# A change to a kernel

A Trainium2 kernel in Tile. Each change is traced through the code before it is run; then its result is given, and at the end why.

## The inputs

From the reference program:

~~~python
D_MODEL = 1024
BATCH = 1
SEQ = 256
DEPTH = 1
CHUNK = 64
Q_BLOCK = 128
SSD_INNER = D_MODEL // 2
SSD_HEAD_DIM = 64
SSD_HEADS = SSD_INNER // SSD_HEAD_DIM
SSD_GROUPS = 2
SSD_STATE = 128
SSD_CONV = 4
SSD_BC = SSD_GROUPS * SSD_STATE
XBC_DIM = SSD_INNER + 2 * SSD_BC
MLA_V = 64
MLA_HEADS = (D_MODEL - SSD_INNER) // MLA_V
MLA_NOPE = 64
MLA_ROPE = 32
Q_LORA = 384
KV_LORA = 256
ROPE_BASE = 10000.0
MIX_WIDTH = SSD_INNER + MLA_HEADS * MLA_V
OFF_Z = 0
OFF_XBC = OFF_Z + SSD_INNER
OFF_DT = OFF_XBC + XBC_DIM
OFF_QA = OFF_DT + SSD_HEADS
OFF_KVA = OFF_QA + Q_LORA
OFF_KR = OFF_KVA + KV_LORA
IN_COLS = OFF_KR + MLA_ROPE
N_EXPERTS = 32
TOP_K = 4
D_FF_EXPERT = 1024
SWIGLU_LIMIT = 7.0
SWIGLU_ALPHA = 1.702
MOE_BLOCK = 256
NORM_EPS = 1e-6
MAX_STREAM_OFFSET = 16384
kernel_name = 'hybrid_ssd_mla_moe_stream_block'
~~~

The reference program's inputs, by name, type and shape:

~~~text
x: float32 [1, 256, 1024]
c: float32 [1, 1024]
positions: int32 [1, 256]
w_ada: float32 [1, 1024, 6144]
b_ada: float32 [1, 6144]
pre_mix_norm: float32 [1, 1024]
w_in: float32 [1, 1024, 2216]
conv_w: float32 [1, 4, 1024]
conv_b: float32 [1, 1024]
dt_bias: float32 [1, 8]
a_log: float32 [1, 8]
d_skip: float32 [1, 8]
ssd_norm: float32 [1, 512]
q_a_norm: float32 [1, 384]
w_q_up: float32 [1, 384, 768]
kv_a_norm: float32 [1, 256]
w_kv_up: float32 [1, 256, 1024]
mla_norm: float32 [1, 512]
w_out: float32 [1, 1024, 1024]
post_mix_norm: float32 [1, 1024]
pre_ffn_norm: float32 [1, 1024]
w_router: float32 [1, 1024, 32]
b_router: float32 [1, 32]
w_gate_up: float32 [1, 32, 1024, 2048]
b_gate_up: float32 [1, 32, 2048]
w_down: float32 [1, 32, 1024, 1024]
b_down: float32 [1, 32, 1024]
post_ffn_norm: float32 [1, 1024]
~~~

## The kernel

This version passes the check below. Parts that the changes do not touch are left out, as marked.

~~~python
import math
from contextlib import ExitStack
import numpy as np
import concourse.bass as bass
import concourse.tile as tile
from concourse import mybir
F32 = mybir.dt.float32
F32R = mybir.dt.float32r
BF = mybir.dt.bfloat16
I32 = mybir.dt.int32
U32 = mybir.dt.uint32
AF = mybir.ActivationFunctionType
OP = mybir.AluOpType
AX = mybir.AxisListType
PSUM = bass.MemoryType.PSUM
D = 1024
S = 256
P = 128
TT = S // P
KT = D // P
# ... lines 21 to 23 left out
FF = 1024
FT = FF // P
CAP = 64
OV = 32
EPS = 1e-6
# ... lines 29 to 37 left out
def constants():
    c = np.zeros((P, IDW + CEND), np.float32)
    i = np.arange(P)
    same = (i[:, None] // CHUNK) == (i[None, :] // CHUNK)
# ... lines 42 to 48 left out
    c[:, CIO : CIO + CAP] = 1.0 + np.arange(CAP)[None, :]
# ... lines 50 to 56 left out
RING = 7
PAIRS = (("w0", "w1"), ("w2", "w3"), ("w4", "w5"), ("w6", "x0"), ("f2", "f3"), ("f4", "f5"), ("f0", "f6"), ("f7", "f8"), ("v1", "v3"))
HALF = {t: (i, j) for i, p in enumerate(PAIRS) for j, t in enumerate(p)}
class Stream:
    def __init__(self, alloc, tags):
        self.alloc, self.free, self.todo, self.held = alloc, list(tags), [], {}
        self.idle, self.pairs, self.want_small = {"x0"}, [], 0
    def want(self, name, load, pair=False):
        self.want_small += not pair
        self.todo.append((name, load, pair))
# ... lines 67 to 95 left out
    def done(self, name):
        self.add(self.held.pop(name)[1])
    def add(self, *tags):
        for t in tags:
            if isinstance(t, int):
                self.pairs.append(t)
            elif self.want_small and t[0] == "w":
# ... lines 103 to 106 left out
def body(ctx, tc, a, out, ne=NE):
    nc = tc.nc
    V, A, G, T, SP = nc.vector, nc.scalar, nc.gpsimd, nc.tensor, nc.sync
    sb = ctx.enter_context(tc.tile_pool(name="sb", bufs=1))
    whole = {}
    def tl(shape, name, tag=None, dt=F32):
        tag = tag or name
        if tag not in HALF:
            return sb.tile(shape, dt, tag=tag, name=name)
        i, j = HALF[tag]
        if i not in whole:
            whole[i] = pair(i, "".join(PAIRS[i]))
        return part_of(whole[i], j, shape)
# ... lines 120 to 129 left out
        return sb.tile([P, 4096], F32, tag=f"pair{tag}", name=name) if isinstance(tag, int) else tl([P, 2048], name, tag)
    idf = tl([P, IDW], "ident")
    A.dma_start(idf, a["cst"][:, 0:IDW])
    ident, freq = idf[:, :P], idf[:, P:]
    early = tl([E_END, P], "early")
    SP.dma_start(early[E_C : E_C + 8, :], a["c"].rearrange("b (k q) -> (b k) q", q=P))
    SP.dma_start(early[E_PM : E_PM + 8, :], a["pre_mix_norm"].rearrange("l (k q) -> (l k) q", q=P))
    SP.dma_start(early[E_B1 : E_B1 + 16, :], a["b_ada"][:, 0:2048].rearrange("l (k q) -> (l k) q", q=P))
# ... lines 138 to 140 left out
    x = tl([P, TT, D], "x")
    for t in range(TT):
        SP.dma_start(x[:, t, :], a["x"].rearrange("b (t p) d -> p (b t) d", p=P)[:, t, :])
# ... lines 144 to 151 left out
    wr = v2[:, 1792:2048].rearrange("p (k e) -> p k e", k=KT)
    bgr = tl([P, 4, P], "bgr")
    g1b = tl([P, D], "g1b")
    small = []
    def side(dst, src):
        small.append((dst, src))
    def rows(r, src, n):
        side(prm[r : r + n, :], src.rearrange("l (k q) -> (l k) q", q=P))
# ... lines 160 to 162 left out
    for r, src, n in ((0, a["b_ada"][:, 3072:5120], 8), (8, a["pre_ffn_norm"], 4)):
        side(prm2[r : r + n, :], src.rearrange("l (k q) -> (l k) q", q=2 * P))
# ... lines 165 to 168 left out
    for j, n in enumerate(("dt_bias", "a_log", "d_skip")):
        side(hd[:, j, :], a[n].to_broadcast([P, NH]))
    for j, o in enumerate((2048, 2560, 5120, 5632)):
        side(badd[32 * j : 32 * j + 1, :], a["b_ada"][:, o : o + 512])
    side(brt, a["b_router"].to_broadcast([P, NE]))
    side(wr.rearrange("p (j r) e -> p j (r e)", r=2), a["w_router"].rearrange("l (j p r) e -> p (l j) (r e)", p=P, r=2))
    side(bgr.rearrange("p r q -> p (r q)"), a["b_gate_up"].rearrange("l e (m q) -> (l e m) q", q=4 * P))
    side(g1b, a["post_mix_norm"].to_broadcast([P, D]))
    st_ = Stream(buffer, [f"w{j}" for j in range(RING)])
# ... lines 178 to 183 left out
    w_gu = a["w_gate_up"].rearrange("l e (j p r) c -> (l e) p j (r c)", p=P, r=2)
    w_dn = a["w_down"].rearrange("l e (j p r) c -> (l e) p j r c", p=P, r=4)
    def ld(view, src):
        def f(t):
            SP.dma_start(view(t), src)
        return f
    def want_mod(h, ks):
        for k0 in ks:
            def f(t, k0=k0):
                tv = t.rearrange("p (k s c) -> p k s c", k=2, s=2)
                for s in range(2):
                    SP.dma_start(tv[:, :, s, :], w_adh[:, k0 : k0 + 2, s, h, :])
            st_.want(f"mod{h}{k0}", f)
# ... lines 197 to 204 left out
    def ld_nat(k0):
        def f(t):
            tv = natv(t)
            SP.dma_start(tv[:, :, 0:392], w_in[:, k0 : k0 + 2, 1536:1928])
            SP.dma_start(tv[:, :, 392:424], w_in[:, k0 : k0 + 2, 2184:2216])
            SP.dma_start(tv[:, :, 424:680], w_in[:, k0 : k0 + 2, 1928:2184])
        return f
    def some(n):
        for _ in range(min(n, len(small))):
            dst, src = small.pop(0)
            def f(dst=dst, src=src):
                tc.keep_in_program_order(SP.dma_start(dst, src))
            st_.side(f)
    want_mod(0, (0, 2, 4, 6))
    for q in range(4):
        st_.want(f"xbc{2 * q}", ld(halves, w_in[:, 2 * q : 2 * q + 2, 512:1536]))
        if q < 2:
            want_mod(1, (4 * q,))
        st_.want(f"nat{2 * q}", ld_nat(2 * q))
        if q < 2:
            want_mod(1, (4 * q + 2,))
    some(8)
    for k0 in range(0, KT, 4):
        st_.want(f"z{k0}", ld(zv, w_in[:, k0 : k0 + 4, 0:512]))
    wq1 = v3[:, 0:768]
    side(wq1, w_q[:, 2, :])
    small.insert(0, small.pop())
    st_.want("wq0", ld(qv, w_q[:, 0:2, :]))
    some(4)
    st_.want("wkv", ld(halves, w_kv))
    some(2)
    def want_wo(*ks):
        for k0 in ks:
            st_.want(f"wo{k0}", ld(halves, w_out[:, k0 : k0 + 2, :]))
    for r in (1, 2):
        want_wo(*{2: (4, 6)}.get(r, ()))
        for k in range(KT):
            st_.want(f"ada{r}{k}", ld(lambda t: t, w_ada[:, k, 2048 * r : 2048 * r + 2048]))
            some(1)
# ... lines 244 to 272 stand in the diff
    onesb = tl([P, P], "onesb", dt=BF)
    V.memset(onesb, 1.0)
    epsc = tl([P, 1], "epsc")
    V.memset(epsc, EPS)
    epsw = tl([P, 1], "epsw")
    halfpi = tl([P, 1], "halfpi")
    V.memset(halfpi, math.pi / 2)
    scr = tl([P, 512], "scr", dt=BF)
    prT = tl([P, P], "prT")
    biasT = tl([P, 4 * P], "biasT")
    gate = tl([P, TT, NE], "gate")
    rkp = tl([P, TT, NE], "rkp")
    cnt = tl([1, NE], "cnt", dt=I32)
    md2 = tl([P, 2, KT], "md2")
    def d_of(q):
        return slice(256 * (q // 2) + q % 2, 256 * (q // 2) + 256, 2)
    def col(r):
        return prT[:, r : r + 1]
    def rstd_of(ss, n, width, name, r=None):
        m = tl([P, n], name + "m")
        A.activation(m, ss, AF.Sqrt, bias=epsc, scale=1.0 / width)
# ... lines 294 to 297 left out
    with ExitStack() as fc:
        ps = fc.enter_context(tc.tile_pool(name="ps", bufs=1, space=PSUM))
        turn = {}
        def bank(name, tag="A"):
            return ps.tile([P, 512], F32, tag=tag, name=name, bufs={"A": 4, "B": 2, "Z": 2}[tag])
        def two(shape, name):
            turn[name] = 1 - turn.get(name, 1)
            return tl(shape, name, f"{name}{turn[name]}")
        flip = [0]
        def evac(dst, src, eng=None):
# ... lines 308 to 310 left out
            if eng == "v":
                V.tensor_copy(dst, src)
            else:
                A.copy(dst, src)
        def transpose_rows(src, nk, evac_fn, tag, first=0):
            for k0 in range(first, nk, 2):
                b = bank("tr", tag)
                bv = b.rearrange("p (k t q) -> p k t q", k=2, t=TT)
                n = min(2, nk - k0)
                for k in range(n):
                    for t in range(TT):
                        T.transpose(bv[:, k, t, :], src[:, t, (k0 + k) * P : (k0 + k + 1) * P], ident)
                evac_fn(k0, n, b)
        pt = bank("pt", "B")
        T.transpose(pt[:, :E_END], early, ident[:E_END, :E_END])
        prE = tl([P, E_END], "prE")
        V.tensor_copy(prE, pt[:, :E_END])
        cact = tl([P, KT], "cact")
        A.activation(cact, prE[:, E_C : E_C + KT], AF.Silu)
        crep = v2[:, 1536:1792].rearrange("p (k e) -> p k e", k=KT)
        V.tensor_copy(crep, cact[:, :, None].to_broadcast([P, KT, 32]))
# ... lines 332 to 339 left out
        V.tensor_scalar(kk, kk, MAGIC, None, op0=OP.subtract)
        rest = 2 * math.pi
        for j, bits in enumerate((7, 9, 11, 24)):
            if j < 3:
                q = 2.0 ** (math.floor(math.log2(rest)) - bits + 1)
                cj = math.floor(rest / q) * q
            else:
                cj = float(np.float32(rest))
            rest -= cj
            V.scalar_tensor_tensor(ang, kk, -cj, ang, op0=OP.mult, op1=OP.add)
        V.tensor_scalar(ang, ang, 0.5, None, op0=OP.mult)
# ... lines 351 to 354 left out
        A.activation(ch_, ang, AF.Sin, bias=halfpi, scale=-1.0)
        cos = tl([P, TT, 16], "cos")
        sin = tl([P, TT, 16], "sin")
        V.scalar_tensor_tensor(sin, sh_, 2.0, ch_, op0=OP.mult, op1=OP.mult)
        V.scalar_tensor_tensor(cos, sh_, -2.0, sh_, op0=OP.mult, op1=OP.mult)
        V.tensor_scalar(cos, cos, 1.0, None, op0=OP.add)
        ssx = tl([P, TT], "ssx")
        xn = tl([P, TT, D], "xn", "f0")
        for t in range(TT):
            A.activation(xn[:, t, :], x[:, t, :], AF.Square, accum_out=ssx[:, t : t + 1])
        rx = rstd_of(ssx, TT, D, "rx")
        for t in range(TT):
            A.activation(xn[:, t, :], x[:, t, :], AF.Copy, scale=rx[:, t : t + 1])
        hT = tl([P, KT, S], "hT", "f1")
        hThl = pair(4, "hThl", F32R)
        hTh, hTl = (part_of(hThl, j, [P, KT, S]) for j in range(2))
        transpose_rows(xn, KT, lambda k0, n, b: evac(hT[:, k0 : k0 + n, :].rearrange("p k s -> p (k s)"), b[:, : n * S], "a"), "A")
        def split(w, i, n=2048, eng=V, parts=1, heng=A, own=None):
# ... lines 373 to 375 left out
            for i in range(parts):
                sl = slice(i * n // parts, (i + 1) * n // parts)
                if heng is A:
                    A.copy(hi[:, sl], w[:, sl])
                else:
                    tc.keep_in_program_order(heng.tensor_copy(hi[:, sl], w[:, sl]))
                eng.tensor_tensor(lo[:, sl], w[:, sl], hi[:, sl], op=OP.subtract)
# ... lines 383 to 387 left out
        a1 = tl([P, KT], "a1")
# ... lines 389 to 396 left out
        def mod_sum(h):
            b = bank("mo", "Z")
            for k0 in range(0, KT, 2):
                w = st_.take(f"mod{h}{k0}").rearrange("p (k s c) -> p k s c", k=2, s=2)
                for k in range(2):
                    for s in range(2):
                        o = 64 * k + 32 * s
                        T.matmul(b[o : o + 32, :], crep[:, k0 + k, :], w[:, k, s, :], start=k0 == 0, stop=k0 == KT - 2)
                st_.done(f"mod{h}{k0}")
            sums[h] = two([P, 512], "md")
            A.copy(sums[h], b)
        def mod_use(h):
            for j in range(4):
                T.matmul(mc[:, 8 * h + 2 * j : 8 * h + 2 * j + 2], sums[h][:, j * P : (j + 1) * P], sel, start=h + j == 0, stop=True,
                         skip_group_check=True)
            half = two([P, 2, 4], "mh")
            ksl = slice(4 * h, 4 * h + 4)
# ... lines 414 to 416 left out
            for j in range(4):
                k = 4 * h + j
                A.activation(hTh[:, k, :], hT[:, k, :], AF.Identity, bias=half[:, 0, j : j + 1], scale=a1[:, k : k + 1])
# ... lines 420 to 423 left out
        def split_xbc(q):
            w = [halves(v) for v in split(st_.take(f"xbc{2 * q}"), 5 + q % 2, parts=2)]
            st_.done(f"xbc{2 * q}")
            return w
        def in_xbc(q, w):
            k0 = 2 * q
            for k in (0, 1):
                for ct in range(8):
                    mm3(pa[ct // 2][:, ct % 2, :], [v[:, k, ct * P : (ct + 1) * P] for v in w], (hTh[:, k0 + k, :], hTl[:, k0 + k, :]),
                        k0 + k == 0 and ct % 2 == 0, k0 + k == KT - 1, skip_group_check=True)
        def split_nat(q):
            w = [natv(v) for v in split(st_.take(f"nat{2 * q}"), 7, 1360, eng=G)]
            st_.done(f"nat{2 * q}")
            return w
        def in_nat(q, w):
            k0 = 2 * q
            for k in (0, 1):
                for t in range(TT):
                    h = [v[:, k0 + k, t * P : (t + 1) * P] for v in (hTh, hTl)]
                    mm3(pn[t][:, :424], h, [v[:, k, 0:424] for v in w], k0 + k == 0 and t == 1, k0 + k == KT - 1, skip_group_check=True)
                    mm3(pn[2][:, t * 256 : t * 256 + 256], h, [v[:, k, 424:680] for v in w], k0 + k + t == 0, k0 + k == KT - 1,
                        skip_group_check=True)
# ... lines 446 to 462 left out
        T.transpose(pt[:, :R_END], prm[:R_END, :], ident[:R_END, :R_END])
        for r in range(2):
            T.transpose(pt[:, R_END + 12 * r : R_END + 12 * r + 12], prm2[:, r::2], ident[:12, :12])
# ... lines 466 to 470 left out
        for t in range(TT):
            V.tensor_copy(qkn[:, t, :QL], pn[t][:, 8 : 8 + QL])
            A.copy(qkn[:, t, QL:], pn[2][:, t * 256 : t * 256 + 256])
        ssq = tl([P, 2 * TT], "ssq")
        dtk = tl([P, TT, 40], "dtk")
        for t in range(TT):
            A.activation(scr[:, :QL], qkn[:, t, :QL], AF.Square, accum_out=ssq[:, t : t + 1])
            A.activation(scr[:, :KVL], qkn[:, t, QL:], AF.Square, accum_out=ssq[:, TT + t : TT + t + 1])
            V.tensor_copy(dtk[:, t, 0:8], pn[t][:, 0:8])
            V.tensor_copy(dtk[:, t, 8:40], pn[t][:, 392:424])
        ordered = tc.manual_schedule(engines={mybir.EngineType.PE})
        ordered.__enter__()
        qkT = part_of(qk, 1, [P, 5, S])
        def ev_gain(k0, n, b):
            for k in range(n):
                r = R_QA + k0 + k
                A.activation(qkT[:, k0 + k, :], b[:, k * S : (k + 1) * S], AF.Copy, scale=col(r))
# ... lines 488 to 490 left out
        def gate_in(k0):
            zc = zv(st_.take(f"z{k0 - k0 % 4}"))[:, k0 % 4 : k0 % 4 + 2, :]
# ... lines 493 to 495 left out
            A.copy(zt[:, 0], zc)
            G.tensor_tensor(zt[:, 1], zc, zt[:, 0], op=OP.subtract)
            if k0 % 4 == 2:
                st_.done(f"z{k0 - 2}")
            for k in range(2):
                for t in range(TT):
                    mm3(pz[t], [v[:, k0 + k, t * P : (t + 1) * P] for v in (hTh, hTl)], [zt[:, j, k, :] for j in range(2)], k0 + k == 0, k0 + k == KT - 1)
            if k0 == KT - 2:
# ... lines 504 to 506 left out
        def rope(dst, src, t, n, cos, sin):
            cb = cos[:, t, None, :].to_broadcast([P, n, 16])
            sb_ = sin[:, t, None, :].to_broadcast([P, n, 16])
            ts_ = [two([P, 4, 16], f"ro{m}_")[:, :n, :] for m in range(1, 5)]
# ... lines 511 to 516 left out
        def q_up(t, h):
# ... lines 518 to 522 left out
            bv = b[:, :384].rearrange("p (h c) -> p h c", h=4)
# ... lines 524 to 528 left out
        def kv_up(t, h):
# ... lines 530 to 533 left out
            bv = b.rearrange("p (h c) -> p h c", h=4)
# ... lines 535 to 539 left out
        ms = []
# ... lines 541 to 543 left out
        def weighed(k):
            w = st_.take(f"ada1{k}")
            for h in range(2):
                sl = slice(1024 * h, 1024 * h + 1024)
# ... lines 548 to 555 left out
        def ada(n=1):
            for _ in range(min(n, len(rows_left))):
# ... lines 558 to 560 left out
                done = (r, k) in ((1, 0), (2, KT - 1))
# ... lines 562 to 647 left out
        def qk_tr(h0):
            for src, dst in ((qn, qT), (kn, kT)):
                b = bank("qkt")
                bv = b.rearrange("p (h t q) -> p h t q", h=2, t=TT)
# ... lines 652 to 657 left out
        on = onx[:, 0:1024].rearrange("p (t c) -> p t c", t=TT)
# ... lines 659 to 661 left out
        at, prs = [], {}
        def score(i):
# ... lines 664 to 666 left out
            bv = b.rearrange("p (h k) -> p h k", h=per)
# ... lines 668 to 672 left out
            pr = two([P, 512], "pr")
            for h in range(per):
                A.activation(pr[:, h * kl : (h + 1) * kl], bv[:, h, :], AF.Exp, bias=mx[:, h : h + 1], scale=SCALE,
                             accum_out=den[:, t, h0 + h : h0 + h + 1])
            prs[i] = pr
        def turn_p(i):
            pr, tb = prs[i], at[3]
# ... lines 680 to 721 left out
        bn = tl([P, TT, 256], "bn")
# ... lines 723 to 725 left out
        def xc_tr(ct):
            b = bank("xt", "B")
            bv = b.rearrange("p (t c q) -> p t c q", t=TT, c=2)
# ... lines 729 to 740 left out
        def cb():
            b = bank("cb", "B")
            for t in range(TT):
                for g in range(2):
                    ts_ = slice(t * P, (t + 1) * P)
# ... lines 746 to 748 left out
        def state(c):
# ... lines 750 to 755 left out
            bv = heads(b)
# ... lines 757 to 777 left out
        def decay(t, h0):
            md = (two([P, 512], "md") if t == 0 else onx[:, 1024 + 128 * h0 : 1536 + 128 * h0]).rearrange("p (h l) -> p h l", h=4)
            b = bank("rr", "B")
            bv = b.rearrange("p (h l) -> p h l", h=4)
# ... lines 782 to 800 left out
        def ev_mix(off, r):
            def f(k0, n, b):
                for k in range(n):
                    h, bk = mixh[:, off + k0 + k, :], b[:, k * S : (k + 1) * S]
                    A.activation(h, bk, AF.Copy, scale=col(r + k0 + k))
# ... lines 806 to 808 left out
        def part(k, i, own=None):
            wo[k] = [halves(v) for v in split(st_.take(f"wo{k}"), i, parts=4, eng=G, heng=G if k >= 4 else A, own=own)]
            st_.done(f"wo{k}")
        def proj(t, h, ks):
            for k in ks:
                mm3(pm[2 * t + h], [v[:, k, t * P : (t + 1) * P] for v in (mixh, mixl)],
                    [v[:, k % 2, h * 512 : h * 512 + 512] for v in wo[k - k % 2]], k == 4, k == 3)
        tiles = [(t, h) for t in range(TT) for h in range(2)]
        def spread(dst, r, j):
            for h in range(2):
                b = bank("bc", "Z")
                T.matmul(b, ones[32 * (j + h) : 32 * (j + h) + 1, :], ms[r][32 * (j + h) : 32 * (j + h) + 1, :], start=True, stop=True)
                V.tensor_tensor(dst[:, h * 512 : h * 512 + 512], b, dst[:, h * 512 : h * 512 + 512], op=OP.mult)
        s2, a2 = md2[:, 0, :], md2[:, 1, :]
        wra = tl([P, KT, NE], "wra")
        def columns():
            b2 = prT[:, R_B2 : R_B2 + 16].rearrange("p (r h q) -> p r h q", r=2, h=2)
            for r in range(2):
                b = bank("mt2", "Z")
                for q in range(4):
                    T.transpose(b[:, q * P : (q + 1) * P], ms[r][:, d_of(q)], ident)
                bv = b.rearrange("p (q j m) -> p j q m", q=4, j=4)[:, 2 - 2 * r : 4 - 2 * r, :, 0]
                V.tensor_tensor(md2[:, r, :].rearrange("p (h q) -> p h q", h=2), bv, b2[:, r], op=OP.add)
            V.scalar_tensor_tensor(a2, a2, 1.0, prT[:, R_PF : R_PF + KT], op0=OP.add, op1=OP.mult)
            V.tensor_tensor(wra, wr, a2[:, :, None].to_broadcast([P, KT, NE]), op=OP.mult)
        def shift_logits():
            sw = tl([P, KT, NE], "sw", "prm")
            V.tensor_tensor(sw, wr, s2[:, :, None].to_broadcast([P, KT, NE]), op=OP.mult)
# ... lines 837 to 839 left out
            T.matmul(b[:, :NE], ones, sr, start=True, stop=True)
            V.tensor_tensor(brt, b[:, :NE], brt, op=OP.add)
        def bias_columns():
            pt = bank("pt", "B")
            bq = bgr.rearrange("p r q -> p (r q)")
            for r in range(4):
                T.transpose(pt[:, r * P : (r + 1) * P], bq[:, r::4], ident)
            evac(biasT.rearrange("p (n r) -> p r n", r=4), pt.rearrange("p (r n) -> p r n", r=4))
        def half_logits(src, h, tag, eng):
            b = bank("x2t", "B")
            for q in range(4):
                T.transpose(b[:, q * P : (q + 1) * P], src[:, h * 512 : h * 512 + 512][:, d_of(q)], ident)
# ... lines 852 to 857 left out
        def warm(n):
            b = bank("warm", "B")
            for _ in range(n):
                T.matmul(b, onesb, scr, start=True, stop=True)
# ... lines 862 to 936 left out
        part(0, 6, "f1")
# ... lines 938 to 948 left out
        spread(g1b, 0, 0)
# ... lines 950 to 955 left out
        st_.add(5)
# ... lines 957 to 966 left out
        def rstd2(ss, r):
            V.tensor_scalar(ss[:, 0:1], ss[:, 0:1], 1.0 / D, EPS, op0=OP.mult, op1=OP.add)
            A.activation(r, ss[:, 1:2], AF.Sqrt, bias=ss[:, 0:1], scale=1.0 / D)
            V.reciprocal(r, r)
        def mixed(t, h):
            sl = slice(h * 512, h * 512 + 512)
            A.activation(scr, pm[2 * t + h], AF.Square, accum_out=ssm[:, t, h : h + 1])
            V.tensor_tensor(pgs[t][:, sl], pm[2 * t + h], g1b[:, sl], op=OP.mult)
        def residual(t):
            rm = tl([P, 1], f"rm{t}")
            rstd2(ssm[:, t, :], rm)
            for h in range(2):
                sl = slice(h * 512, h * 512 + 512)
                V.scalar_tensor_tensor(x[:, t, sl], pgs[t][:, sl], rm, x[:, t, sl], op0=OP.mult, op1=OP.add)
                A.activation(scr, x[:, t, sl], AF.Square, accum_out=ss2[:, t, h : h + 1])
# ... lines 982 to 984 left out
        def chosen(t):
# ... lines 986 to 988 left out
            V.tensor_tensor(eq[:, t], cst[:, CE : CE + NE, None].to_broadcast([P, NE, 4]), ixf[:, t, None, :].to_broadcast([P, NE, 4]), op=OP.is_equal)
            with nc.allow_low_precision(reason="zeros and ones"):
# ... lines 991 to 1003 left out
        st_.add(4, 6, 7)
# ... lines 1005 to 1011 left out
        use = [half_logits(x[:, 1, :], h, f"pr{h}", "va"[h]) for h in range(2)]
# ... lines 1013 to 1015 left out
        st_.add(8)
        logits(1)
        chosen(1)
        warm(6)
        rank(1)
        pc_ = bank("ct")
        for t in range(TT):
            T.matmul(pc_[0:1, 0:NE], onesb[:, 0:1], mskb[:, t, :], start=t == 0, stop=t == TT - 1)
        tc.keep_in_program_order(V.tensor_copy(cnt, pc_[0:1, 0:NE]))
    mp = ctx.enter_context(tc.tile_pool(name="mp", bufs=1, space=PSUM))
    acc = tl([P, TT, D], "acc", "f1")
    iota = cst[:, CIO : CIO + CAP]
    def gather(e):
        oh = tl([P, TT, CAP], "oh", f"oh{e % 2}")
        for t in range(TT):
            V.tensor_scalar(oh[:, t, :], iota, rkp[:, t, e : e + 1], r2[:, t : t + 1], op0=OP.is_equal, op1=OP.mult)
        pg = mp.tile([P, 512], F32, tag="sm", name="pg")
        for t in range(TT):
            for h in range(2):
                T.matmul(pg[64 * h : 64 * h + 64, :], oh[:, t, :], x[:, t, h * 512 : h * 512 + 512], start=t == 0, stop=t == TT - 1)
# ... lines 1036 to 1056 stand in the diff
        A.copy(gs[0], gu[0])
        copy(gs[1], gu[1])
# ... lines 1059 to 1089 stand in the diff
        for f in range(FT):
            for g in range(2):
                ch = g ^ swap
                T.matmul(py[64 * g : 64 * g + 64, :], ac[:, f, :], wd(f, ch),
                         start=f == 0, stop=f == FT - 1)
        return py
    def keep_down(e, py):
        if e % 2 == 0:
            comb[0] = tl([P, 512], "cm0", "pv2")
            comb[1] = tl([P, 512], "cm1", "bn")
        A.copy(comb[e & 1][0:64, :], py[0:64, :])
        V.tensor_copy(comb[(e & 1) ^ 1][64:128, :], py[64:128, :])
    def spread_cols(es):
        go = tl([P, TT, 4, CAP], "go", "pt0")
        for t in range(TT):
            for j, ee in enumerate(es):
                V.tensor_scalar(go[:, t, j, :], iota, rkp[:, t, ee : ee + 1], gate[:, t, ee : ee + 1], op0=OP.is_equal, op1=OP.mult)
        return go
    def spread_mats(go, tag="bgr"):
        pg = mp.tile([P, 2, TT, P], F32, tag="sm", name="pgt")
        for ch in range(2):
            for t in range(TT):
                T.transpose(pg[:, ch, t, :], go[:, t, 2 * ch : 2 * ch + 2, :].rearrange("p j s -> p (j s)"), ident)
        gt = tl([P, 2, TT, P], "gtm", tag)
        A.copy(gt, pg)
        return gt
    bias_left = [(t, ch) for t in range(TT) for ch in range(2)]
    def scatter(lhs, rhs, bias=None, tag="pc", chs=(0, 1), ts=range(TT)):
        for t in ts:
            for ch in chs:
                pc = mp.tile([P, 512], F32, tag=tag, name="pc", bufs=2)
                if bias is not None and (t, ch) == bias_left[0]:
                    T.matmul(pc, bias[:, t, :], end[0:NE, D + ch * 512 : D + ch * 512 + 512], start=True, stop=False)
                T.matmul(pc, lhs(t, ch), rhs(ch), start=bias is None or (t, ch) != bias_left[0], stop=True)
                V.tensor_tensor(acc[:, t, ch * 512 : ch * 512 + 512], acc[:, t, ch * 512 : ch * 512 + 512], pc, op=OP.add)
    def warm(n):
        b = mp.tile([P, 512], F32, tag="tp", name="warm", bufs=2)
        for _ in range(n):
            T.matmul(b, onesb, scr, start=True, stop=True)
    ovs = tl([P, 4, 2, OV], "ovs")
    def ov_up(e, rk, wg, tag):
        ovt = tl([P, TT, 2, P], "ovt", tag)
        io = iota[:, :OV]
        oh = tl([P, TT, OV], "oho")
        go = tl([P, TT, 5, OV], "goo", "md1")
# ... lines 1135 to 1137 left out
        pg = mp.tile([P, 256], F32, tag="sm", name="pgo")
        for t in range(TT):
            for j in range(4):
                T.matmul(pg[OV * j : OV * j + OV, :], oh[:, t, :], x[:, t, j * 256 : j * 256 + 256], start=t == 0, stop=t == TT - 1)
        xg = tl([P, 256], "xgo", "pt1")
        A.copy(xg, pg)
        G.memset(go, 0.0)
        for t in range(TT):
            for j in (0, 2, 4):
                V.tensor_scalar(go[:, t, j, :], io, rk[:, t : t + 1], gate[:, t, e : e + 1], op0=OP.is_equal, op1=OP.mult)
        warm(5)
        pg = mp.tile([P, 2, 4, OV], F32, tag="sm", name="pgp")
        for c in range(2):
            T.transpose(pg[:, c].rearrange("p j s -> p (j s)"), xg[:, c::2], ident)
        xT = tl([P, KT, OV], "xTo", "pv0")
        V.tensor_tensor(xT.rearrange("p (j c) s -> p c j s", c=2), pg, a2.rearrange("p (j c) -> p c j", c=2)[:, :, :, None].to_broadcast([P, 2, 4, OV]), op=OP.mult)
        V.tensor_tensor(xT, xT, s2[:, :, None].to_broadcast([P, KT, OV]), op=OP.add)
        pg = mp.tile([P, TT, 2, P], F32, tag="sm", name="pgq")
        for t in range(TT):
            for ch in range(2):
                T.transpose(pg[:, t, ch, :], go[:, t, ch : ch + 4].rearrange("p j s -> p (j s)"), ident)
        A.copy(ovt, pg)
# ... lines 1160 to 1166 stand in the diff
        tp = mp.tile([P, 4, 2, 2, OV], F32, tag="sm", name="tpo")
        for c in range(4):
            T.transpose(tp[:, c].rearrange("p g h s -> p (g h s)"), gs[:, rows_of(c)], ident)
        warm(8)
        u = tl([P, 4, 2, 2, OV], "uo", "pv0")
        for g in range(2):
            bv = biasT[:, e * 16 + 8 * g : e * 16 + 8 * g + 8].rearrange("p (h c) -> p c h", h=2)
            V.tensor_tensor(u[:, :, g], tp[:, :, g], bv[:, :, :, None].to_broadcast([P, 4, 2, OV]), op=OP.add)
        V.tensor_scalar(u, u, 7.0, None, op0=OP.min)
        A.activation(ovs, u[:, :, 0], AF.Sigmoid, scale=1.702)
        V.tensor_scalar(u[:, :, 1], u[:, :, 1], -7.0, 1.0, op0=OP.max, op1=OP.add)
        V.tensor_tensor(ovs, ovs, u[:, :, 0], op=OP.mult)
        V.tensor_tensor(ovs, ovs, u[:, :, 1], op=OP.mult)
        return ovt
    def ov_down(wd, ovt):
        py = mp.tile([P, 512], F32, tag="py", name="pyo")
        for i in range(4):
            for z in range(2):
                f = 2 * i + z
                for ch in range(2):
                    o = 64 * z + 32 * ch
                    T.matmul(py[o : o + OV, :], ovs[:, f % 4, f // 4, :], wd(f, ch), start=i == 0, stop=i == 3)
        yo = tl([P, 512], "yo", "md1")
        A.copy(yo, py)
        scatter(lambda t, ch: ovt[:, t, ch, :], lambda ch: yo)
    def overflow(e, wg, wd, tag):
        n = nc.values_load(cnt[0:1, e : e + 1], min_val=0, max_val=S)
        with tc.If(n > CAP, label=f"more{e}"):
            rk = tl([P, TT], "rk")
            first = CAP + OV * (e % 2)
            def blocks():
                V.tensor_scalar(rk, rkp[:, :, e], float(first), None, op0=OP.subtract)
                with tc.For_i(0, (n - first + OV - 1) // OV, 1):
                    ov_down(wd, ov_up(e, rk, wg, tag))
                    V.tensor_scalar(rk, rk, float(OV), None, op0=OP.subtract)
            if first == CAP:
                blocks()
            else:
                with tc.If(n > first):
                    blocks()
                V.tensor_scalar(rk, rkp[:, :, e], float(CAP), None, op0=OP.subtract)
                ov_down(wd, ov_up(e, rk, wg, tag))
    def gates_by_expert():
        pg = mp.tile([P, TT, P], F32, tag="sm", name="pgb")
        for t in range(TT):
            T.transpose(pg[:NE, t, :], gate[:, t, :], ident)
        gT = tl([NE, TT, P], "gT", "prm")
        A.copy(gT, pg[:NE])
        return gT
    def gain():
# ... lines 1217 to 1224 stand in the diff
    xT = gathered(0, gather(0))
    e4 = tl([P, TT, 4], "e4")
    tc.keep_in_program_order(V.tensor_tensor(e4, m8[:, :, 0:4], m8[:, :, 0:1].to_broadcast([P, TT, 4]), op=OP.subtract))
    A.activation(e4, e4, AF.Exp)
    d4 = tl([P, TT], "d4")
    V.tensor_reduce(d4, e4, axis=AX.X, op=OP.add)
    V.reciprocal(d4, d4)
    V.tensor_tensor(e4, e4, d4[:, :, None].to_broadcast([P, TT, 4]), op=OP.mult)
    for t in range(TT):
        V.tensor_tensor(eq[:, t], eq[:, t], e4[:, t, None, :].to_broadcast([P, NE, 4]), op=OP.mult)
# ... lines 1235 to 1246 stand in the diff
            st_.done(f"dn{e}_{j}")
    bias = None
    last = ne - 1
# ... lines 1250 to 1262 stand in the diff
        if ahead:
            overflow(e, wg, wd, f"pr{(e + ahead) % 2}")
# ... lines 1265 to 1271 stand in the diff
            xTn = gathered(e + 1, xg)
        if e % 2 == 0 and e < last - 1:
            go = spread_cols((e, e + 1, e + 1, e))
# ... lines 1275 to 1282 stand in the diff
            st_.done(f"gu{e}_{j}")
        if e == 9:
            end = late[0]
            bias = gates_by_expert()
        pair = e > 0 and e % 2 == 0
        if pair and e < last - 1:
            scatter(lambda t, ch: gt[:, ch, t, :], lambda ch: comb[ch], bias)
# ... lines 1290 to 1354 stand in the diff
        if (t, h) == (1, 0):
            A.activation(acc[:, t, sl], acc[:, t, sl], AF.Copy, scale=rf)
# ... lines 1357 to 1366 stand in the diff
    normed(1, 0)
    normed(1, 1)
    for t, h in ((0, 0), (0, 1), (1, 1), (1, 0)):
        sl = slice(h * 512, h * 512 + 512)
        SP.dma_start(out[0, t * P : (t + 1) * P, sl], x[:, t, sl])
    ordered.__exit__(None, None, None)
_INS = ["x", "c", "positions", "w_ada", "b_ada", "pre_mix_norm", "w_in", "conv_w", "conv_b", "dt_bias", "a_log", "d_skip",
        "ssd_norm", "q_a_norm", "w_q_up", "kv_a_norm", "w_kv_up", "mla_norm", "w_out", "post_mix_norm", "pre_ffn_norm",
        "w_router", "b_router", "w_gate_up", "b_gate_up", "w_down", "b_down", "post_ffn_norm"]
def kernel(**inputs):
    import concourse.bacc as bacc
    from concourse.bass_utils import run_bass_kernel_spmd
    nc = bacc.Bacc("TRN2", target_bir_lowering=False, num_devices=1, dynamic_dma_scratch_size=256)
    arrays = {f"in_{n}": np.ascontiguousarray(inputs[n]) for n in _INS}
    arrays["in_cst"] = constants()
    aps = {n[3:]: nc.dram_tensor(n, v.shape, mybir.dt.from_np(v.dtype), kind="ExternalInput").ap() for n, v in arrays.items()}
    out = nc.dram_tensor("out_0", (1, S, D), F32, kind="ExternalOutput").ap()
    with tile.TileContext(nc, schedule_with_timeline_sim=True) as tc, ExitStack() as ctx:
        body(ctx, tc, aps, out)
    r = run_bass_kernel_spmd(nc, [arrays], core_ids=[0])
    return r.results[0]["out_0"]
~~~

## The check

Each version is built for the chip and then run in the instruction-level simulator with its race detector on. The run must end, and the outputs must be finite and agree with the reference within bounds. A version can fail by a data race, a semaphore race, a deadlock, NaN or inf, wrong values, a read of memory that it has not written, or a refusal by the build. The simulator fills memory that was never written with NaN and refuses most reads of bytes that still belong to an earlier tile. Tile gives a tile its slot at its first write; tiles of one tag take their slots in the order in which the code first writes them, while other ready work may be reordered; a deadlock over slots is found when the kernel is built.

## Change 1, to the kernel above

~~~diff
--- before.py
+++ after.py
@@ -244,29 +244,23 @@
     want_wo(0, 2)
     late = []
     def ld_end(t):
-        SP.dma_start(t[:, 0:D], a["post_ffn_norm"].to_broadcast([P, D]))
+        for h in range(2):
+            SP.dma_start(t[64 + 32 * h : 65 + 32 * h, D : D + 512], a["post_ffn_norm"][:, 512 * h : 512 * h + 512])
         SP.dma_start(t[0:NE, D : 2 * D], a["b_down"].rearrange("l e d -> (l e) d"))
-    def ld_last(ch):
+    w_guh = a["w_gate_up"].rearrange("l e (j p r) (g h c) -> (l e) p j (r g) h c", p=P, r=2, g=2, h=2)
+    def ld_half(e, h, i):
         def f(t):
-            def go(j, r0, n, c0, w):
-                SP.dma_start(halfv(t)[:, 4 * j + r0 : 4 * j + r0 + n, c0 : c0 + w], w_dn[ne - 1][:, j, r0 : r0 + n, 512 * ch + c0 : 512 * ch + c0 + w])
-            for c0, w in ((0, 256), (256, 256)) if ch else ((0, 512),):
-                go(0, 0, 4, c0, w)
-                if c0 == 0:
-                    go(1, 0, 4, c0, w)
-                else:
-                    go(1, 0, 2, c0, w)
-                    go(1, 2, 2, c0, w)
+            tv = t.rearrange("p (j m c) -> p j m c", j=2, m=4)
+            for j in range(2):
+                SP.dma_start(tv[:, j], w_guh[e][:, 2 * i + j, :, h, :])
         return f
-    def halfv(t):
-        return t.rearrange("p (f c) -> p f c", f=FT)
     for e in range(ne):
         if e == 8:
             st_.side(lambda: late.append(tl([P, 2 * D], "end", "v2")) or ld_end(late[0]))
         for j in range(KT // 2):
-            st_.want(f"gu{e}_{j}", ld(lambda t: t, w_gu[e][:, j]), True)
+            st_.want(f"gu{e}_{j}", ld(lambda t: t, w_gu[e][:, j]) if e < ne - 1 else ld_half(e, j // 2, j % 2), True)
         for j in range(2):
-            st_.want(f"dn{e}_{j}", ld(lambda t: t, w_dn[e][:, j].rearrange("p r c -> p (r c)")) if e < ne - 1 else ld_last(j), True)
+            st_.want(f"dn{e}_{j}", ld(lambda t: t, w_dn[e][:, j].rearrange("p r c -> p (r c)")), True)
     st_.pump()
     ones = tl([P, P], "ones")
     V.memset(ones, 1.0)
@@ -1036,21 +1030,21 @@
         xg = tl([P, 512], "xg", "pt1")
         A.copy(xg, pg)
         return xg
-    def gathered(e, xg):
+    def gathered(e, xg, tag=None):
         pg = mp.tile([P, 4, 2, CAP], F32, tag="sm", name="pgt")
         for q in range(4):
             T.transpose(pg[:, q].rearrange("p h s -> p (h s)"), xg[:, d_of(q)], ident)
-        xT = tl([P, KT, CAP], "xT", f"pr{e % 2}")
+        xT = tl([P, KT, CAP], "xT", tag or f"pr{e % 2}")
         V.tensor_tensor(xT.rearrange("p (h q) s -> p q h s", h=2), pg, a2.rearrange("p (h q) -> p q h", h=2)[:, :, :, None].to_broadcast([P, 4, 2, CAP]), op=OP.mult)
         V.tensor_tensor(xT, xT, s2[:, :, None].to_broadcast([P, KT, CAP]), op=OP.add)
         return xT
     def halves_of_up():
         return [mp.tile([P, 512], F32, tag="gu", name="gu", bufs=2) for _ in range(2)]
-    def up(gu, xT, ws, ks):
+    def up(gu, xT, ws, ks, hs=range(2)):
         for k in ks:
-            for h in range(2):
+            for h in hs:
                 for g in range(2):
-                    T.matmul(gu[h][64 * g : 64 * g + 64, :], xT[:, k, :], ws(k)[:, g * 1024 + h * 512 : g * 1024 + h * 512 + 512],
+                    T.matmul(gu[h][64 * g : 64 * g + 64, :], xT[:, k, :], ws(k, 2 * g + h),
                              start=k == 0, stop=k == KT - 1)
     def up_out(gu, tag, copy=V.tensor_copy):
         gs = [tl([P, 512], f"gs{h}", (tag, "md0")[h]) for h in range(2)]
@@ -1059,31 +1053,33 @@
         return gs
     def rows_of(c):
         return slice(c, 512, 4)
-    def act(e, gs, parts=1):
-        tp = [mp.tile([P, 4, 2, CAP], F32, tag="tp", name="tp", bufs=2) for _ in range(2)]
-        u = tl([P, FT, 2, CAP], "u", "g1b")
-        sg = tl([P, FT, CAP], "sg", "pv0")
-        ac = tl([P, FT, CAP], "ac", "pv1")
-        bv = biasT[:, e * 16 : e * 16 + 16].rearrange("p (g f) -> p f g", g=2)
-        for f in range(FT):
-            T.transpose(tp[f // 4][:, f % 4].rearrange("p g s -> p (g s)"), gs[f // 4][:, rows_of(f % 4)], ident)
-        n = FT // parts
-        def biased(i):
-            fs = slice(i * n, i * n + n)
-            for h in range(i * n // 4, (i + 1) * n // 4):
-                hs = slice(4 * h, 4 * h + 4)
-                V.tensor_tensor(u[:, hs], tp[h], bv[:, hs, :, None].to_broadcast([P, 4, 2, CAP]), op=OP.add)
-        biased(0)
-        for i in range(parts):
-            fs = slice(i * n, i * n + n)
+    def act(e, gs):
+        return Act(e).turn(gs, range(2)).biased(range(2)).rest(0, FT).ac
+    class Act:
+        def __init__(self, e):
+            self.tp = [mp.tile([P, 4, 2, CAP], F32, tag="tp", name="tp", bufs=2) for _ in range(2)]
+            self.u = tl([P, FT, 2, CAP], "u", "g1b")
+            self.sg = tl([P, FT, CAP], "sg", "pv0")
+            self.ac = tl([P, FT, CAP], "ac", "pv1")
+            self.bv = biasT[:, e * 16 : e * 16 + 16].rearrange("p (g f) -> p f g", g=2)
+        def turn(self, gs, hs):
+            for f in range(4 * hs[0], 4 * hs[-1] + 4):
+                T.transpose(self.tp[f // 4][:, f % 4].rearrange("p g s -> p (g s)"), gs[f // 4][:, rows_of(f % 4)], ident)
+            return self
+        def biased(self, hs):
+            for h in hs:
+                fs = slice(4 * h, 4 * h + 4)
+                V.tensor_tensor(self.u[:, fs], self.tp[h], self.bv[:, fs, :, None].to_broadcast([P, 4, 2, CAP]), op=OP.add)
+            return self
+        def rest(self, f0, f1):
+            fs = slice(f0, f1)
+            u, sg = self.u, self.sg
             V.tensor_scalar(u[:, fs], u[:, fs], 7.0, None, op0=OP.min)
             A.activation(sg[:, fs], u[:, fs, 0, :], AF.Sigmoid, scale=1.702)
             V.tensor_scalar(u[:, fs, 1, :], u[:, fs, 1, :], -7.0, 1.0, op0=OP.max, op1=OP.add)
             V.tensor_tensor(sg[:, fs], sg[:, fs], u[:, fs, 0, :], op=OP.mult)
-            V.tensor_tensor(ac[:, fs], sg[:, fs], u[:, fs, 1, :], op=OP.mult)
-            if i + 1 < parts:
-                biased(i + 1)
-        return ac
+            V.tensor_tensor(self.ac[:, fs], sg[:, fs], u[:, fs, 1, :], op=OP.mult)
+            return self
     comb = [None, None]
     def down(e, ac, wd, swap):
         py = mp.tile([P, 512], F32, tag="py", name="py")
@@ -1160,7 +1156,7 @@
         gu = mp.tile([P, 512], F32, tag="py", name="guo")
         for k in range(KT):
             for j in range(4):
-                T.matmul(gu[OV * j : OV * j + OV, :], xT[:, k, :], wg(k)[:, j * 512 : j * 512 + 512], start=k == 0, stop=k == KT - 1)
+                T.matmul(gu[OV * j : OV * j + OV, :], xT[:, k, :], wg(k, j), start=k == 0, stop=k == KT - 1)
         gs = tl([P, 512], "gso", "md1")
         A.copy(gs, gu)
         warm(2)
@@ -1217,8 +1213,10 @@
         for h in range(2):
             sl = slice(h * 512, h * 512 + 512)
             b = mp.tile([P, 512], F32, tag="pc", name="bc", bufs=2)
-            T.matmul(b, ones[64 + 32 * h : 65 + 32 * h, :], ms[1][64 + 32 * h : 65 + 32 * h, :], start=True, stop=True)
-            V.tensor_tensor(end[:, sl], b, end[:, sl], op=OP.mult)
+            r = slice(64 + 32 * h, 65 + 32 * h)
+            V.tensor_tensor(ms[1][r, :], ms[1][r, :], end[r, D : D + 512], op=OP.mult)
+            T.matmul(b, ones[r, :], ms[1][r, :], start=True, stop=True)
+            A.copy(end[:, sl], b)
         return end[:, 0:D]
     G.memset(acc, 0.0)
     gs = wd = gt = None
@@ -1235,12 +1233,16 @@
     V.tensor_reduce(gate, eq, axis=AX.X, op=OP.add)
     def weights_down(e):
         ts_ = [st_.take(f"dn{e}_{j}") for j in range(2)]
-        if e < ne - 1:
-            return lambda f, ch: ts_[f // 4][:, f % 4 * D + ch * 512 : f % 4 * D + ch * 512 + 512]
-        return lambda f, ch: halfv(ts_[ch])[:, f, :]
+        return lambda f, ch: ts_[f // 4][:, f % 4 * D + ch * 512 : f % 4 * D + ch * 512 + 512]
     def weights_up(e):
         ts_ = [st_.take(f"gu{e}_{j}") for j in range(KT // 2)]
-        return lambda k: ts_[k // 2][:, k % 2 * 2 * FF : k % 2 * 2 * FF + 2 * FF]
+        def quarter(k, j):
+            if e < ne - 1:
+                o = k % 2 * 2 * FF + 512 * j
+                return ts_[k // 2][:, o : o + 512]
+            o = k % 4 * 1024 + j // 2 * 512
+            return ts_[j % 2 * 2 + k // 4][:, o : o + 512]
+        return quarter
     def finish_down(e, ac, wd):
         keep_down(e, down(e, ac, wd, e & 1))
         for j in range(2):
@@ -1250,13 +1252,9 @@
     for e in range(ne):
         wg = weights_up(e)
         wdp, wd = wd, weights_down(e)
-        ahead = e in (0, 2, 3, last)
-        if e == last - 1:
-            finish_down(e - 1, ac, wdp)
+        ahead = e in (0, 2, 3)
         if e == last:
-            py = down(e - 1, ac, wdp, 0)
-            ylp = tl([P, 512], "yl", "pv2")
-            A.copy(ylp, py)
+            break
         gu = halves_of_up()
         tc.mark_branch_hint_location(f"more{e}", engines=[mybir.EngineType.PE])
         up(gu, xT, wg, range(0, 2))
@@ -1265,7 +1263,7 @@
             st_.done(f"gu{e}_0")
         if e < last - 1:
             xg = gather(e + 1)
-        if 0 < e < last - 1:
+        if 0 < e < last:
             finish_down(e - 1, ac, wdp)
         up(gu, xT, wg, range(2, 4))
         if e < last - 1:
@@ -1275,8 +1273,9 @@
         if e == 19:
             g2b = gain()
         up(gu, xT, wg, range(4, 8))
-        xT = xTn if e < last - 1 else xTl
-        gs = up_out(gu, "g1b", A.copy if e == last else V.tensor_copy)
+        if e < last - 1:
+            xT = xTn
+        gs = up_out(gu, "g1b")
         if not ahead:
             overflow(e, wg, wd, f"pr{(e + ahead) % 2}")
         for j in range(1 if ahead else 0, KT // 2):
@@ -1290,65 +1289,90 @@
             if bias is not None:
                 bias_left.pop(0)
                 bias = bias if bias_left else None
-        ac = act(e, gs, 2 if e == last else 1)
+        ac = act(e, gs)
         if pair and e == last - 1:
             scatter(lambda t, ch: gt[:, ch, t, :], lambda ch: comb[ch])
-        if e == last - 1:
-            gt = gtl
-        elif e % 2 == 0:
+        if e % 2 == 0 and e < last - 1:
             gt = spread_mats(go)
-        if e == last - 2:
-            xTl = gathered(last, gather(last))
+        if e == last - 6:
+            xTl = gathered(last, gather(last), "xl")
             gtl = spread_mats(spread_cols((last - 1, last - 1, last, last)), "cbs")
+    gu = halves_of_up()
+    parts = ((0, 512), (512, 256), (768, 256))
+    fin = {}
+    def ylp_into(t, ch, tag):
+        fin[t, ch] = mp.tile([P, 512], F32, tag=tag, name="fin", bufs=2)
+        if ch:
+            T.matmul(fin[t, ch], ident, acc[:, t, 512:1024], start=True, stop=False)
+        T.matmul(fin[t, ch], gtl[64 * ch : 64 * ch + 64, 0, t, :], ylp[64 * ch : 64 * ch + 64, :], start=not ch, stop=False)
+    tc.mark_branch_hint_location(f"more{last}", engines=[mybir.EngineType.PE])
+    up(gu, xTl, wg, range(0, 4), (0,))
+    py = down(last - 1, ac, wdp, 0)
+    ylp = tl([P, 512], "yl", "pv2")
+    A.copy(ylp, py)
+    for j in range(2):
+        st_.done(f"dn{last - 1}_{j}")
+    up(gu, xTl, wg, range(4, 8), (0,))
+    act_ = Act(last)
+    gs = [tl([P, 512], f"gs{h}", ("bn", "md0")[h]) for h in range(2)]
+    A.copy(gs[0], gu[0])
+    up(gu, xTl, wg, range(0, 2), (1,))
+    act_.turn(gs, (0,)).biased((0,)).rest(0, 4)
+    up(gu, xTl, wg, range(2, 4), (1,))
+    overflow(last, wg, wd, "pr0")
+    for t in range(TT):
+        ylp_into(t, 0, "pc")
+    up(gu, xTl, wg, range(4, 8), (1,))
+    A.copy(gs[1], gu[1])
     tc.keep_in_program_order(A.activation(epsw, epsc, AF.Sqrt))
     ssf = tl([P, TT, 3], "ssf")
-    parts = ((0, 512), (512, 256), (768, 256))
-    def gained(t, i):
-        c0, w = parts[i]
-        src = fin[t, i][:, 0:w] if i == 2 else acc[:, t, c0 : c0 + w]
-        V.tensor_tensor(acc[:, t, c0 : c0 + w], src, g2b[:, c0 : c0 + w], op=OP.mult)
-    def last_scatter(t, i, now=True):
-        c0, w = parts[i]
-        fv = fin[t, i][:, 0:w]
-        T.matmul(fv, gt[:, 1, t, :], yl[i], start=False, stop=True)
-        if i < 2:
-            V.tensor_tensor(acc[:, t, c0 : c0 + w], acc[:, t, c0 : c0 + w], fv, op=OP.add)
-            fv = acc[:, t, c0 : c0 + w]
-        A.activation(scr[:, 0:w], fv, AF.Square, accum_out=ssf[:, t, i : i + 1])
-        if i == 0:
-            V.tensor_scalar(ssf[:, t, 0:1], ssf[:, t, 0:1], 1.0 / D, EPS, op0=OP.mult, op1=OP.add)
-        elif i == 1:
-            V.scalar_tensor_tensor(ssf[:, t, 1:2], ssf[:, t, 1:2], 1.0 / D, ssf[:, t, 0:1], op0=OP.mult, op1=OP.add)
-        else:
-            A.activation(ssf[:, t, 2:3], ssf[:, t, 2:3], AF.Sqrt, bias=ssf[:, t, 1:2], scale=1.0 / D)
-        if now:
-            gained(t, i)
-    fin = {}
-    for i, tag in ((0, "gu"), (1, "pc"), (2, "tp")):
-        c0, w = parts[i]
-        ch = c0 // 512
-        for t in range(TT):
-            fin[t, i] = mp.tile([P, 512], F32, tag=tag, name="fin", bufs=2)
-            fv = fin[t, i][:, 0:w]
-            if i == 2:
-                T.matmul(fv, ident, acc[:, t, c0 : c0 + w], start=True, stop=False)
-            T.matmul(fv, gt[64 * ch : 64 * ch + 64, 0, t, :], ylp[64 * ch : 64 * ch + 64, c0 % 512 : c0 % 512 + w], start=i < 2, stop=False)
     ordered.__exit__(None, None, None)
     ordered = tc.manual_schedule(engines={mybir.EngineType.PE, mybir.EngineType.Activation, mybir.EngineType.DVE})
     ordered.__enter__()
+    pyl = [mp.tile([P, 512], F32, tag=tag, name="pyl") for tag in ("py", "sm")]
+    def down_part(fs, ch, c0=0, w=512):
+        for f in fs:
+            g = f % 2
+            T.matmul(pyl[ch][64 * g : 64 * g + 64, c0 : c0 + w], act_.ac[:, f, :], wd(f, ch)[:, c0 : c0 + w], start=f < 2, stop=f >= 6)
+    down_part(range(0, 4), 0)
+    act_.turn(gs, (1,)).biased((1,)).rest(4, 8)
+    down_part(range(0, 4), 1)
+    for t in range(TT):
+        ylp_into(t, 1, "gu")
+    down_part(range(4, 8), 0)
+    down_part(range(4, 8), 1, 0, 256)
+    down_part(range(4, 8), 1, 256, 256)
     yl = []
     for i, (c0, w) in enumerate(parts):
-        py = mp.tile([P, 512], F32, tag=("py", "sm", "py")[i], name="pyl")
-        for f0 in (0, 4):
-            for f in range(f0, f0 + 4):
-                g = f % 2
-                wv = wd(f, c0 // 512)[:, c0 % 512 : c0 % 512 + w]
-                T.matmul(py[64 * g : 64 * g + 64, 0:w], ac[:, f, :], wv, start=f < 2, stop=f >= 6)
         yl.append(tl([P, w], f"yl{i}", ("bn", "pt0", "md1")[i]))
-        A.copy(yl[i], py[:, 0:w])
-        if i:
-            for t in range(TT):
-                last_scatter(t, i - 1)
+        A.copy(yl[i], pyl[min(i, 1)][:, c0 % 512 : c0 % 512 + w])
+    def fin_of(t, i):
+        c0, w = parts[i]
+        return fin[t, min(i, 1)][:, c0 % 512 : c0 % 512 + w]
+    def gained(t, i):
+        c0, w = parts[i]
+        V.tensor_tensor(acc[:, t, c0 : c0 + w], fin_of(t, i) if i else acc[:, t, c0 : c0 + w], g2b[:, c0 : c0 + w], op=OP.mult)
+    def last_scatter(t, i):
+        T.matmul(fin_of(t, i), gtl[:, 1, t, :], yl[i], start=False, stop=True)
+    def squares(t, i):
+        c0, w = parts[i]
+        A.activation(scr[:, 0:w], fin_of(t, i) if i else acc[:, t, c0 : c0 + w], AF.Square, accum_out=ssf[:, t, i : i + 1])
+    def rooted(t):
+        V.tensor_scalar(ssf[:, t, 0:1], ssf[:, t, 0:1], 1.0 / D, EPS, op0=OP.mult, op1=OP.add)
+        V.scalar_tensor_tensor(ssf[:, t, 1:2], ssf[:, t, 1:2], 1.0 / D, ssf[:, t, 0:1], op0=OP.mult, op1=OP.add)
+    for i in range(3):
+        for t in range(TT):
+            last_scatter(t, i)
+    for t in range(TT):
+        V.tensor_tensor(acc[:, t, 0:512], acc[:, t, 0:512], fin[t, 0], op=OP.add)
+    for i in range(2):
+        for t in range(TT):
+            squares(t, i)
+    for i in range(2):
+        for t in range(TT):
+            gained(t, i)
+    for t in range(TT):
+        rooted(t)
     def normed(t, h):
         sl = slice(h * 512, h * 512 + 512)
         rf = ssf[:, t, 2:3]
@@ -1357,10 +1381,12 @@
             G.tensor_tensor(x[:, t, sl], x[:, t, sl], acc[:, t, sl], op=OP.add)
         else:
             V.scalar_tensor_tensor(x[:, t, sl], acc[:, t, sl], rf, x[:, t, sl], op0=OP.mult, op1=OP.add)
-    last_scatter(0, 2)
+    for t in range(TT):
+        squares(t, 2)
+        A.activation(ssf[:, t, 2:3], ssf[:, t, 2:3], AF.Sqrt, bias=ssf[:, t, 1:2], scale=1.0 / D)
+    gained(0, 2)
     V.reciprocal(ssf[:, 0, 2:3], ssf[:, 0, 2:3])
     normed(0, 0)
-    last_scatter(1, 2, False)
     V.reciprocal(ssf[:, 1, 2:3], ssf[:, 1, 2:3])
     normed(0, 1)
     gained(1, 2)
~~~

### Trace

1. Hunks in order.
 - Loads: `ld_end` now puts `post_ffn_norm` halves on rows 64 and 96 of `end`, columns D to D+512. `ld_last`/`halfv` go. `ld_half` loads the last expert's `gu` tiles by column half.
 - `gathered` takes a tag; `up` takes `hs` and calls `ws(k, j)`.
 - `act` becomes class `Act`, with tiles `tp` (PSUM tag "tp", 2 slots), `u` ("g1b"), `sg` ("pv0"), `ac` ("pv1").
 - `ov_up` calls `wg(k, j)`.
 - `gain` multiplies row r of `ms[1]`, broadcasts it by matmul and copies it to `end[:, sl]`.
 - `weights_down` and `weights_up` are re-indexed.
 - The loop breaks at `last`; `finish_down(e-1)` takes one place for all 0 < e < last; `xTl`/`gtl` move to e = 25 with new tag "xl".
 - The last expert is written out after the loop, with `overflow(last, wg, wd, "pr0")` in its middle, then `fin`, `pyl`, `yl` and the norm tail.

2. Does `ld_end` collide with `b_down`? `b_down` fills rows 0 to 31 of columns D to 2D, while the gains fill rows 64 and 96. In `gain`, `end[r, D : D + 512]` with r = 64 or 96 reads exactly those bytes. `ms[1][r, :]` and `end[r, ...]` start on the same partition, so both SBUF inputs share a quadrant, which the Trainium skill's Vector page asks for. `A.copy(end[:, sl], b)` writes columns 0 to 1023 on all rows before `g2b` is read. ScalarE reading PSUM is legal. This closes.

3. Does `quarter` find the bytes that `ld_half` wrote? For the last expert, `gu31_j` is `ld_half(31, j // 2, j % 2)`, so tile 2h+i holds half h of row blocks 2i and 2i+1, as (j', m, c) with m = 2r+g. For k = 5, g = 1, h = 0: `j = 2`, tile 0*2 + 5//4 = 1, offset 5%4*1024 + 512 = 1536. Row block 5 has j' = 0 and r = 1, so m = 3 and 3*512 = 1536. For k = 7, g = 0, h = 1: tile 3, offset 3072; j' = 1, r = 1, m = 2 gives 2048+1024 = 3072. In the source view, (r g) merges strides 2048 and 1024 with g of 2, a uniform stride of 1024. For earlier experts, k = 3, j = 3 gives 2048+1536 = 3584, the same as the old g*1024+h*512 within the second row. `ov_up`'s j is the same quarter index. This closes.

4. Can the weight stream run out of buffers? At the top of trip 31 the holders are dn30 (2), gu31 (4) and dn31 (2): 8 of 9 pairs. At the top of trip 30 dn29 (2), gu30 (4) and dn30 (2) again take 8, and `finish_down(29)` frees 2 during the trip. `st_.done(f"dn{last - 1}_{j}")` pops names that are still held. No shortage appears; `take` and `pump` themselves are left out.

5. Does moving `xTl` to e = 25 break a tag? "xl" is 8*64*4 = 2048 bytes, and the total cannot be formed from the printed lines. `gather(31)` uses oh1, and trip 26 rewrites oh1 later for expert 27. `xg` ("pt1") from trip 25 was already consumed by `gathered(26)`. `go` of 24 was consumed by `spread_mats` at trip 24. `gtl` in "cbs" has no later printed rival. At e = 30 the `gt` made at 28 meets `comb` of 28 and 29, since `finish_down(29)` has run in that trip. This closes apart from the unformed space sum.

6. PSUM in the written-out tail.
 - `gu[0]` and `gu[1]` take both "gu" slots; `fin[t, 1]` needs them after `A.copy(gs[0], gu[0])` and `A.copy(gs[1], gu[1])`, both earlier in the code.
 - `fin[t, 0]` takes "pc" after `overflow`'s scatters.
 - `fin[t, 1]` starts with a full-bank identity matmul, then adds with `start=False`.
 - `pyl` starts each 64-row half at f = 0 and f = 1, then accumulates; the split into column ranges 0:256 and 256:512 at f = 4 to 7 starts nothing.
 - `tp[0]` is written before `overflow`, `tp[1]` after it, and `warm` in between can use the free slot or the one `biased((0,))` has drained.
 The banks close.

7. SBUF tags around the moved `overflow`. The code order is:
 - `act_.turn(gs, (0,)).biased((0,)).rest(0, 4)`
 - `up(gu, xTl, wg, range(2, 4), (1,))`
 - `overflow(last, wg, wd, "pr0")`
 - later `act_.turn(gs, (1,)).biased((1,)).rest(4, 8)`.
 `Act` sets `self.sg = tl([P, FT, CAP], "sg", "pv0")`. Is "pv0" wanted by `overflow`? Yes: `xT = tl([P, KT, OV], "xTo", "pv0")` and `u = tl([P, 4, 2, 2, OV], "uo", "pv0")` in `ov_up`. "pv0" is not in `PAIRS`, so `tl` returns `sb.tile(...)` from a pool made with `bufs=1`: one slot.

8. What frees that slot? `rest(0, 4)` makes `sg`'s first write with `A.activation(sg[:, fs], ...)`, so `sg` owns the slot. `rest(4, 8)` on the same object writes `sg[:, 4:8]` and reads it twice more. The tile can be released only after its last accessor, which is the product into `ac[:, 4:8]`. Thus `xTo`'s first write, `V.tensor_tensor(xT.rearrange(...), pg, a2...)`, waits for `rest(4, 8)`.

9. Could `rest(4, 8)` be scheduled ahead of the If block, since other ready work may move? It needs `u[:, 4:8]` from `biased((1,))`, which reads `tp[1]`, filled by `turn(gs, (1,))`. Those transposes read `gs[1]`, copied from `gu[1]` after `up(gu, xTl, wg, range(4, 8), (1,))`. All of these are PE instructions written after `overflow`, and `ordered = tc.manual_schedule(engines={mybir.EngineType.PE})` is open until after `A.copy(gs[1], gu[1])`; the block opened next holds PE, Activation and DVE in order too. So PE reaches `up(4..8)` only after the PE work in the block: `T.matmul(gu[OV * j ...], xT[:, k, :], wg(k, j), ...)`, which reads `xTo`. The block is also one discrete unit to the scheduler.

10. The cycle: `xTo` waits for `sg`'s slot; `sg` waits for `rest(4, 8)`; that waits for PE work behind the block; the block contains `xTo`. Does an untaken branch avoid it? No: slots are allotted when the kernel is built, whether or not n > CAP at run time. The other calls escape because `overflow` stands before `ac = act(e, gs)` in each trip, with the previous `sg` finished; the old last trip also called it before `act`.

11. The tags "md1", "pt1", "pr0", "rk", "oho", "sm" and "py", which the block also asks for, have no live tile across it. `ylp` ("pv2"), `gs[0]` ("bn"), `u` ("g1b") and `ac` ("pv1") live across it, but the printed block does not request them; lines 1135 to 1137 are left out. Only "pv0" closes a loop.

12. Weighing: the layout, stream and PSUM accesses agree with their readers. The "pv0" slot cycle is independent of schedule and data, and it is met while the kernel is being built. A space refusal from 2 KiB of "xl" is only possible. The forecast is a deadlock over the slot of "pv0", found by the build.

Verdict before the run: it deadlocks (chance of passing: 5 in 100).

### Result

The version deadlocked.

~~~text
DeadlockException: Deadlock detected!
Tile xTo_13668 (needed by I-13593, BassTileConditionalBlock from kernel.py::1190) is waiting for a slot of tag 'pv0' of pool 'sb' (bufs=1); all of that tag's slots are held by sg_13556.
If the tiles on a line above must be live at the same time, raise bufs= for their tag or give some of them another tag.
  line 1410, in kernel: with tile.TileContext(nc, schedule_with_timeline_sim=True) as tc, ExitStack() as ctx:
~~~

## Trying a fix

Steps 7 to 10 found this fault. The message's `xTo_13668` is the first "pv0" tile inside `overflow(last, wg, wd, "pr0")`, and `sg_13556` is the last expert's `sg`, open from `rest(0, 4)` to `rest(4, 8)`. `sg` needs another slot there: "pr1" fits and is idle once `xTl` uses "xl".

~~~diff
--- before.py
+++ after.py
@@ -1060,5 +1060,5 @@
             self.tp = [mp.tile([P, 4, 2, CAP], F32, tag="tp", name="tp", bufs=2) for _ in range(2)]
             self.u = tl([P, FT, 2, CAP], "u", "g1b")
-            self.sg = tl([P, FT, CAP], "sg", "pv0")
+            self.sg = tl([P, FT, CAP], "sg", "pv0" if e < ne - 1 else "pr1")
             self.ac = tl([P, FT, CAP], "ac", "pv1")
             self.bv = biasT[:, e * 16 : e * 16 + 16].rearrange("p (g f) -> p f g", g=2)
~~~

"pr1" already holds `xT` of the same 2048 bytes, so no space is added. Its last printed users are `xT` of expert 29 and that expert's overflow, both finished before `rest(0, 4)`; the last overflow asks for "pr0". `xTo` and `uo` then wait only for expert 30's `sg`. What remains is a fault hidden so far, chiefly the accumulation in `pyl[1]` and `fin[t, 1]` continued by column ranges, or a left-out use of "pr1". Passing is likelier than not. Chance of passing: 77 in 100.

The patched version stopped with an error in the simulator.

~~~text
RuntimeError: I-13961: start=False matmul into pyl_13928 outside an open accumulation group in that PSUM bank (none started, already stopped, or the data belongs to another group): missing start=True?
~~~

### A second try, on top of the first

The "pv0" deadlock is gone, and a fault it hid now shows. The message names a `start=False` matmul into a `pyl` tile with no open group in its bank. In `pyl[1]`, f = 0 and 1 open both 64-row halves at full width. `down_part(range(4, 8), 1, 0, 256)` has `stop=f >= 6`, so f = 6 and 7 close them; the next call, for columns 256 to 511, then adds at f = 4 into a closed group. The same slip stands in `last_scatter`: i = 1 stops the group of `fin[t, 1]`, and i = 2 adds to it. Each bank needs one stop, after all its sums. Full-width matmuls give that, leaving no column without a stop; every reader of either bank stands after both column ranges, so it waits for both anyway.

~~~diff
--- before.py
+++ after.py
@@ -1341,10 +1341,8 @@
         ylp_into(t, 1, "gu")
     down_part(range(4, 8), 0)
-    down_part(range(4, 8), 1, 0, 256)
-    down_part(range(4, 8), 1, 256, 256)
-    yl = []
+    down_part(range(4, 8), 1)
+    yl = [tl([P, 512], f"yl{i}", ("bn", "pt0")[i]) for i in range(2)]
     for i, (c0, w) in enumerate(parts):
-        yl.append(tl([P, w], f"yl{i}", ("bn", "pt0", "md1")[i]))
-        A.copy(yl[i], pyl[min(i, 1)][:, c0 % 512 : c0 % 512 + w])
+        A.copy(yl[min(i, 1)][:, c0 % 512 : c0 % 512 + w], pyl[min(i, 1)][:, c0 % 512 : c0 % 512 + w])
     def fin_of(t, i):
         c0, w = parts[i]
@@ -1354,5 +1352,5 @@
         V.tensor_tensor(acc[:, t, c0 : c0 + w], fin_of(t, i) if i else acc[:, t, c0 : c0 + w], g2b[:, c0 : c0 + w], op=OP.mult)
     def last_scatter(t, i):
-        T.matmul(fin_of(t, i), gtl[:, 1, t, :], yl[i], start=False, stop=True)
+        T.matmul(fin[t, i], gtl[:, 1, t, :], yl[i], start=False, stop=True)
     def squares(t, i):
         c0, w = parts[i]
@@ -1361,5 +1359,5 @@
         V.tensor_scalar(ssf[:, t, 0:1], ssf[:, t, 0:1], 1.0 / D, EPS, op0=OP.mult, op1=OP.add)
         V.scalar_tensor_tensor(ssf[:, t, 1:2], ssf[:, t, 1:2], 1.0 / D, ssf[:, t, 0:1], op0=OP.mult, op1=OP.add)
-    for i in range(3):
+    for i in range(2):
         for t in range(TT):
             last_scatter(t, i)
~~~

Each 64-row half of `pyl[1]` now has one start and one stop, and each `fin[t, 1]` is started by the identity matmul and stopped once. The tile `yl1` grows to 512 columns in "pt0", which `go` with 2 * 4 * 64 = 512 elements already filled, so space does not change. Both column copies write it before the scatter reads it. The sums keep their terms. A later fault in the norm tail or a left-out line is the remaining risk, and a small one. Chance of passing: 86 in 100.

The patched version passed the check.

The run confirms that with `sg` in "pr1" the build finishes, and that the full-width sums pass the group check; it was not run on a chip. The patch cures the fault and keeps `overflow` where the change put it. It gives up the column split of the last `down_part` and of `last_scatter`. "Each bank needs one stop" is false for `pyl[1]`: f = 6 and f = 7 stop one 64-row half each. The first try's "only" is too strong for `uo`, which shares the slot of "pv0" with `xTo` and so waits for `xTo` too. Placing `overflow` before `rest(0, 4)` is another repair.

## Why change 1 failed

The rule is one slot per tag with `bufs=1`: a tile that is first written before a conditional block and used after it must not share its tag with a tile that the block writes, when the later use waits behind the block. It comes from the code and the first message. Before the change, `overflow` preceded `ac = act(e, gs)` in every trip, so `sg` was written and read wholly after the block.

The second fault has its own rule, which the second message gives: in the simulator, a `start=False` matmul without `skip_group_check=True` must fall in an accumulation group that is still open in its bank. Before the change, each `pyl` tile held one column range with its own start and stop, and so did each `fin[t, i]`. The Trainium skill's PSUM page says that setting `last_mm` has no observable effect on hardware. An early stop on columns already started would therefore not change the sums there, and on this point only the checker objects.

On a chip. The build stops while the instructions are being ordered, so no program exists and nothing reaches a chip.

The trace in hindsight. The forecast was right, by the true cause. Steps 7 to 10 decided it: `sg` live across the block, `xTo` inside it, one slot, PE order closing the loop.

Step 9 has false words: "All of these are PE instructions". `A.copy(gs[1], gu[1])` is ScalarE work and `biased((1,))` is VectorE work; only `up` and the transposes run on PE, which suffices for the cycle.

Step 11 wrongly lists `gs[0]` among the tiles that live across the block. Its last reader is `act_.turn(gs, (0,))`, which stands before `overflow`; the later `turn` reads only `gs[1]`. The block's printed lines do not ask for "bn", so the forecast does not change.

Step 6 ends with "The banks close", but it did not ask when an accumulation group closes. It noted that the column ranges of f = 4 to 7 start nothing, yet not that the first range stops the group which the second still needs. The first try's run refused exactly that. The like order in `fin[t, 1]` was mended in the same patch, so no run tested it alone.

The patched version, which keeps both the 2048 bytes of "xl" and the stream, settles them. Steps 4 and 11 rested partly on left-out lines.

To carry over. When a per-trip helper is split into stages and a conditional block is moved between them, list the tags the block writes and check that no single-slot tile of those tags is live from an earlier stage to a later one, especially where an in-order engine puts the later stage behind the block. When a matmul without `skip_group_check=True` is also split by columns within one bank, check that no range stops the group before the last range has been added.
